# A change to a kernel

A Trainium2 kernel in raw Bass. Each change is traced through the code before it is run; then its result is given, and at the end why.

## The inputs

From the reference program:

~~~python
D_MODEL = 1024
BATCH = 1
SEQ = 128
DEPTH = 2
DEC_BATCH = 1
DEC_SEQ = 512
PAST_LEN = 128
GRID_W = 64
HEAD_DIM = 64
N_HEADS = 8
N_KV_HEADS = 2
ATTN_WIDTH = N_HEADS * HEAD_DIM
KV_WIDTH = N_KV_HEADS * HEAD_DIM
POOL_WIDTH = D_MODEL - ATTN_WIDTH
POOL_WINDOWS = (2, 4, 8, 16)
N_POOL_GROUPS = 4
POOL_GROUP_DIM = POOL_WIDTH // N_POOL_GROUPS
IN_WIDTH = ATTN_WIDTH + 2 * KV_WIDTH + POOL_WIDTH
D_FF = 2816
CONV_WIDTH = 3
Q_BLOCK = 128
ROPE_THETA = 10000.0
EPS = 1e-6
N_MOD = 6
kernel_name = 'hybrid_attn_pool_diffusion_trunk'
_drawn_inputs = setup_inputs
def setup_inputs(seed: int = 0) -> dict:
    key = jax.random.key(seed)
    ks = jax.random.split(key, 24)
    nrm = jax.random.normal
    f32 = jnp.float32
    d = D_MODEL
    return {
        'x_prompt': nrm(ks[0], (BATCH, SEQ, d), f32),
        'x_sample': nrm(ks[1], (DEC_BATCH, DEC_SEQ, d), f32),
        'cache_k': nrm(ks[2], (DEC_BATCH, DEPTH, PAST_LEN, N_KV_HEADS, HEAD_DIM), f32),
        'cache_v': nrm(ks[3], (DEC_BATCH, DEPTH, PAST_LEN, N_KV_HEADS, HEAD_DIM), f32),
        'c': nrm(ks[4], (DEC_BATCH, d), f32),
        'c_ctx': nrm(ks[5], (d,), f32),
        'w_mod': nrm(ks[6], (DEPTH, d, N_MOD * d), f32) * (0.5 * d ** -0.5),
        'b_mod': nrm(ks[7], (DEPTH, N_MOD * d), f32) * 0.01,
        'norm1_g': 1.0 + 0.05 * nrm(ks[8], (DEPTH, d), f32),
        'w_in': nrm(ks[9], (DEPTH, d, IN_WIDTH), f32) * d ** -0.5,
        'q_norm_g': 1.0 + 0.05 * nrm(ks[10], (DEPTH, HEAD_DIM), f32),
        'k_norm_g': 1.0 + 0.05 * nrm(ks[11], (DEPTH, HEAD_DIM), f32),
        'w_pool': nrm(ks[12], (DEPTH, N_POOL_GROUPS, POOL_GROUP_DIM, POOL_GROUP_DIM), f32) * POOL_GROUP_DIM ** -0.5,
        'pool_scale': 1.0 + 0.05 * nrm(ks[13], (DEPTH, POOL_WIDTH), f32),
        'w_out': nrm(ks[14], (DEPTH, d, d), f32) * d ** -0.5,
        'norm2_g': 1.0 + 0.05 * nrm(ks[15], (DEPTH, d), f32),
        'w_up': nrm(ks[16], (DEPTH, d, 2 * D_FF), f32) * d ** -0.5,
        'conv_w': nrm(ks[17], (DEPTH, CONV_WIDTH, 2 * D_FF), f32) * CONV_WIDTH ** -0.5,
        'conv_b': nrm(ks[18], (DEPTH, 2 * D_FF), f32) * 0.01,
        'w_down': nrm(ks[19], (DEPTH, D_FF, d), f32) * D_FF ** -0.5,
        'final_norm_g': 1.0 + 0.05 * nrm(ks[20], (d,), f32),
    }
def setup_inputs(seed=0):
    import zlib
    import numpy as np
    out = dict(_drawn_inputs(seed))
    spreads = {}
    factors = {'cache_k': 8.0,
     'cache_v': 6.665,
     'b_mod': 3.696,
     'q_norm_g': 8.0,
     'pool_scale': 3.926,
     'conv_b': 8.0}
    for name, (base, spread) in spreads.items():
        noise = np.random.default_rng([zlib.crc32(name.encode()), seed]).standard_normal(out[name].shape)
        drawn = base * np.exp(spread * noise) if base else spread * noise
        out[name] = __import__('jax').numpy.asarray(drawn.astype(out[name].dtype))
    for name, factor in factors.items():
        out[name] = (out[name] * factor).astype(out[name].dtype)
    return out
~~~

## The kernel

This version passes the check below. Parts that the changes do not touch are left out, as marked.

~~~python
from contextlib import ExitStack
import numpy as np
import concourse.bass as bass
from concourse import mybir
F32 = mybir.dt.float32
F32R = mybir.dt.float32r
ALU = mybir.AluOpType
ACT = mybir.ActivationFunctionType
AX_X = mybir.AxisListType.X
P = 128
HALF = P // 2
QUAD = 32
# ... lines 13 to 20 left out
    ident = np.eye(P, dtype=np.float32)
# ... lines 22 to 28 left out
    axis, second, freq = d // (2 * quarter), (d // quarter) % 2, d % quarter
# ... lines 30 to 41 left out
def build(nc, x_prompt, x_sample, cache_k, cache_v, c, c_ctx, w_mod, b_mod, norm1_g, w_in,
          q_norm_g, k_norm_g, w_pool, pool_scale, w_out, norm2_g, w_up, conv_w, conv_b,
          w_down, final_norm_g, consts, y_prompt, y_sample, new_k, new_v):
    DEPTH, D, IN_WIDTH = w_in.shape
    TP, TS = x_prompt.shape[1], x_sample.shape[1]
    T = TP + TS
    PAST = cache_k.shape[2]
    HD = cache_k.shape[4]
    KV = cache_k.shape[3] * HD
    NPOOL = w_pool.shape[1]
    AW = D - NPOOL * P
# ... lines 53 to 55 left out
    NK = D // P
    NT = T // P
    NQ = AW // P
    NF = FF // P
    NG = 2
    FG = NF // NG
    N_MOD = 6
    SCALE = float(HD) ** -0.5
    assert TP == P and TS % P == 0 and KV == P and PAST == P and NF % NG == 0
    SEG = ((0, 0, TP), (1, TP, T))
    EDGE = 3 * P
    HALVES = ((0, EDGE), (EDGE, T))
# ... lines 68 to 78 left out
    IN_U, IN_K, IN_V, IN_Q = 0, NPOOL, NPOOL + 1, NPOOL + 2
# ... lines 80 to 82 left out
    def tile_in(L):
        return L * PER_LAYER
# ... lines 85 to 93 left out
        at = 0 if b == 1 else NH // 2
# ... lines 95 to 101 left out
    GROUP_END = {end: i for i, (end, _, _) in enumerate(GROUPS)}
    with ExitStack() as ctx:
        def sb(name, shape, dt=F32, at=ctx):
            return at.enter_context(nc.sbuf_tensor(name, shape, dt))
        def sem(name):
            return ctx.enter_context(nc.semaphore(name))
# ... lines 108 to 112 left out
        mod_acc = sb("mod_acc", [P, 2, D])
# ... lines 114 to 116 left out
        ident, head_ones, ones = (cst[:, i * P:(i + 1) * P] for i in range(3))
# ... lines 118 to 120 left out
        vec = sb("vec", [P, DEPTH, 3, P])
        mod = sb("mod", [P, DEPTH, N_MOD, 2, NK])
        gain = sb("gain", [P, DEPTH, 2, 2, NK])
# ... lines 124 to 129 left out
        sq = sb("sq", [P, 2, T])
        ssum = sb("ssum", [P, T])
        v_feat = sb("v_feat", [P, T])
        prob = [sq[:, 0, :], sq[:, 1, :], v_feat[:, :]]
        small = sb("small", [P, 3, 4])
# ... lines 135 to 156 stand in the diff
            with ExitStack() as own:
                qk = sb("qk", [P, 3, T], at=own)
                k_rstd = sb("k_rstd", [P, T], at=own)
                keys = sb("keys", [P, T + PAST], at=own)
                q_st = sb("q_st", [P, NH, T], F32R, at=own)
# ... lines 162 to 168 left out
                U_W = U_S + TS + PAD
                u = sb("u", [P, NPOOL, U_W], at=own)
                tree = sb("tree", [P, 2, U_W], at=own)
            sq_place = [sq[:, 0, :], sq[:, 1, :], prob_t[:, 0, :], prob_t[:, 1, :], sq[:, 0, :]]
# ... lines 173 to 181 left out
        with ExitStack() as own:
            yout = sb("yout", [P, NT, D], at=own)
            yf = sb("yf", [P, 2, T], at=own)
# ... lines 185 to 190 stand in the diff
        V_FIN = (2, 44)
        N_ROWS = (114, 88, 52)
        assert 2 * NF == 44 and NK == 8
        def v(L, place, i, n=1):
            return vec[:, L, place[0], ds(place[1] + i, n)]
        s_const, s_rows, s_x = sem("const_loaded"), sem("rows_loaded"), [sem(f"x_loaded{b}") for b in range(5)]
        s_crow = sem("cond_rows_loaded")
        s_vec_t, s_vec = sem("vec_transposed"), sem("vec_ready")
        s_cond, s_eps = sem("cond_ready"), sem("eps_ready")
        s_xt, s_xe, s_xe_dve = sem("x_transposed"), sem("x_evacuated"), sem("x_evacuated_by_vector")
# ... lines 201 to 207 stand in the diff
        s_gain, s_mfirst = sem("gain_ready"), sem("first_used")
        s_xsq = sem("x_squares_summed")
        s_mraw = [sem(f"mod_loaded{i}") for i in range(2)]
        s_macc, s_mred, s_mod = sem("mod_accumulated"), sem("mod_reduced"), sem("mod_ready")
# ... lines 212 to 215 left out
        s_stat, s_sd, s_rstd, s_bc = sem("stat_done"), sem("std_ready"), sem("rstd_ready"), sem("rstd_spread")
        s_nt, s_hhi, s_h = sem("normed"), sem("h_hi_ready"), sem("h_ready")
# ... lines 218 to 222 left out
        s_qsq, s_qst, s_qsd, s_qrs = sem("qk_squared"), sem("qk_stat"), sem("qk_std"), sem("qk_rstd_ready")
# ... lines 224 to 231 left out
        s_upad, s_u, s_tree, s_tstep, s_pooled = sem("pads_cleared"), sem("u_ready"), sem("window_sums"), sem("tree_step"), sem("pooled")
        s_pm, s_phi, s_plo = sem("pool_mixed"), sem("pool_hi"), sem("pool_lo")
        s_qs_hi, s_qs, s_ks_hi, s_ks = sem("query_hi"), sem("query_split"), sem("key_hi"), sem("keys_split")
# ... lines 235 to 241 stand in the diff
        s_act, s_ahi, s_alo = sem("act_ready"), sem("act_hi_ready"), sem("act_lo_ready")
# ... lines 243 to 251 left out
        def mlp_chunks(L, g):
            first = L * N_MOD + 5 + 3 * g
            return [C if C < DEPTH * N_MOD else None for C in range(first, first + 3)]
        def o_place(G):
            _, b, pairs = GROUPS[G]
            at = ((G // 2 + (1 if b == 0 else 0)) % 2) * 512
            src = pair[3][:, at:at + len(pairs) * P].rearrange("p (t c) -> p t c", t=len(pairs))
# ... lines 259 to 270 left out
        def y_rest(b):
# ... lines 272 to 274 left out
            at = 512 + (Y_VECTOR.index(b) * 2 * P if b in B_TILES else 0)
# ... lines 276 to 281 stand in the diff
            return E_TILE.index(n) if n in E_TILE else None
# ... lines 283 to 294 left out
        def _(sp):
            def load_w(n, s, src, nk):
                if not isinstance(n, int) or n >= 2:
                    sp.wait_ge(s_wlo, n - 1)
                sp.dma_start(w_raw[:, s, 0:nk, :], src).then_inc(s_raw[s], 16)
            def load_mod(C, k, s):
                if C is None:
                    return
                if not isinstance(k, int) or unit(C, k) >= 2:
                    sp.wait_ge(s_macc, 2 * k + (2 * unit(C, 0) - 2))
# ... lines 305 to 323 stand in the diff
                load_w(tile_in(L) + n, n % 2, w_in_v[L][:, :, IN_COLUMN[n]:IN_COLUMN[n] + P], NK)
            def load_out(L, m):
                load_w(tile_out(L) + m, m % 2, w_out_v[L][:, :, m * P:(m + 1) * P], NK)
            for i, src in enumerate((c_ctx, c.rearrange("a d -> (a d)"))):
                sp.dma_start(cond_rows[i * NK:(i + 1) * NK, :], src.rearrange("(r c) -> r c", c=P)).then_inc(s_crow, 16)
            sp.dma_start(ident, consts[:, 0:P]).then_inc(s_const0, 16)
            sp.dma_start(fold, consts[:, n_const - P:n_const]).then_inc(s_const0, 16)
            for b in range(NT):
                src = x_prompt[0] if b == 0 else x_sample[0, (b - 1) * P:b * P, :]
                sp.dma_start(xin[:, b, :], src).then_inc(s_x[b], 16)
            load_first(0)
            for n in range(2):
# ... lines 336 to 343 stand in the diff
            for L in range(DEPTH):
                if L > 0:
                    sp.wait_ge(s_o, L * NU)
                sp.dma_start(past[:, 0, :], cache_k[0, L].rearrange("t h d -> t (h d)")).then_inc(s_past, 16)
                sp.dma_start(past[:, 1, :], cache_v[0, L].rearrange("t h d -> t (h d)")).then_inc(s_past, 16)
# ... lines 349 to 379 left out
                for g in range(NG):
                    A, B, C = mlp_chunks(L, g)
# ... lines 382 to 418 left out
        def _(pool):
# ... lines 420 to 446 left out
            pool.memset(cond_cols, 0.0).then_inc(s_c32z, 1)
            for L in range(DEPTH):
                if L > 0:
                    pool.wait_ge(s_lin, tile_in(L))
                else:
# ... lines 452 to 458 stand in the diff
                pool.wait_ge(s_upad, 3 * (L + 1))
                if L == 0:
                    pool.wait_ge(s_const, 16)
                for g in range(NPOOL):
                    pool.wait_ge(s_u, 2 * (L * NPOOL + g + 1))
                    src, lo, hi = u[:, g, :], 0, U_W
                    for r in range(g + 1):
                        left, right = (1, 0) if r == 0 else (2 ** (r - 1), 2 ** (r - 1))
                        lo, hi = lo + left, hi - right
                        dst = tree[:, r % 2, :]
# ... lines 469 to 475 left out
                        src = dst
# ... lines 477 to 524 left out
        def _(act_e):
            def hi(n, s, nk):
                act_e.wait_ge(s_raw[s], 16 * slot_loads(n, s))
                if not isinstance(n, int) or n >= 2:
                    act_e.wait_ge(s_lin, n - 1)
                act_e.activation(w_hi[:, s, 0:nk, :], w_raw[:, s, 0:nk, :], ACT.Copy).then_inc(s_whi, 1)
# ... lines 531 to 567 left out
            def norm(i, L, which, n, upd, early, after):
# ... lines 569 to 591 left out
                for k in range(NK):
                    for ci, a, b in SEG_B:
                        act_e.wait_ge(s_nt, 2 * (i * NK + k) + 1 + ci)
                        act_e.activation(in_hi[:, k, a:b], norm_t[:, k % 2, a:b], ACT.Identity,
                                         bias=mod[:, L, 3 * which, ci, k:k + 1]).then_inc(s_hhi, 1)
# ... lines 597 to 608 left out
            for src, at in ((q_norm_g, 112), (k_norm_g, 113)):
                for i in range(2):
                    act_e.dma_start(rows[at:at + 1, :, 0, i * HD:(i + 1) * HD],
                                    src.rearrange("l (r c) -> r l c", r=1)).then_inc(s_rows, 16)
            for tap, (t, at) in enumerate(V_TAP):
                act_e.dma_start(rows[at:at + 2 * NF, :, t, :],
# ... lines 615 to 620 stand in the diff
                    act_e.wait_ge(s_xsq, b - 1)
                act_e.activation(mod_raw[:, b % 2, :], xin[:, b, :],
                                 ACT.Square, accum_out=rtok[:, b:b + 1]).then_inc(s_xsq, 1)
# ... lines 624 to 657 stand in the diff
                def k_std():
                    act_e.wait_ge(s_qst, 2 * L + 1)
                    act_e.activation(k_rstd[:, :], lin[2], ACT.Sqrt, bias=eps[:, 0:1], scale=1.0 / HD).then_inc(s_qsd, 1)
                def q_std():
                    act_e.wait_ge(s_qst, 2 * L + 2)
                    act_e.activation(std_rows, pair[3][:, 0:T], ACT.Sqrt, bias=eps[:, 1:2],
                                     scale=1.0 / (HD * SCALE ** 2)).then_inc(s_qsd, 1)
                def q_hi(e, heads=(0, 1)):
                    act_e.wait_ge(s_qk, L * NE + e + 1)
                    for i in heads:
                        a = i * HALF
                        act_e.activation(q_st[a:a + HALF, 2 * (e - 1) + i, :], qk[a:a + HALF, e % 3, :],
                                         ACT.Copy).then_inc(s_qs_hi, 1)
                for n in range(N_IN):
                    N = tile_in(L) + n
                    if L == 0 and n == NK + 1:
                        act_e.wait_ge(s_second, NK)
# ... lines 675 to 699 stand in the diff
                        act_e.wait_ge(s_vt, L + 1)
# ... lines 701 to 721 left out
                for g in range(NPOOL):
                    act_e.wait_ge(s_pm, L * NPOOL + g + 1)
                    act_e.activation(in_hi[:, NQ + g, :], pooled_place[g], ACT.Copy,
                                     scale=v(L, V_PS, g)).then_inc(s_phi, 1)
# ... lines 726 to 837 left out
        def _(dve):
# ... lines 839 to 846 left out
            def lo(n, s, nk):
                dve.wait_ge(s_whi, n + 1)
                if isinstance(n, int) and n in OWN:
                    hi_, lo_ = own_place(n)
                    dve.tensor_tensor(lo_, w_raw[:, s, 0:nk, :], hi_.bitcast(F32), ALU.subtract).then_inc(s_wlo, 1)
                    return
                dve.tensor_tensor(w_lo[:, s, 0:nk, :], w_raw[:, s, 0:nk, :], w_hi[:, s, 0:nk, :].bitcast(F32),
                                  ALU.subtract).then_inc(s_wlo, 1)
# ... lines 855 to 987 left out
            def residual(N, s, L, ch, m):
                dve.wait_ge(s_lin, N + 1)
                for ci, a, b in SEG:
                    ins = dve.scalar_tensor_tensor(out=x[:, m, a:b], in0=lin[s][:, a:b],
                                                   scalar=mod[:, L, ch, ci, m:m + 1], in1=x[:, m, a:b],
                                                   op0=ALU.mult, op1=ALU.add)
                ins.then_inc(s_xupd, 1)
            for k in XE_VECTOR:
                dve.wait_ge(s_xt, k + 1)
                dve.tensor_copy(x[:, k, :], pair[k % 2][:, 0:T]).then_inc(s_xe_dve, 1)
# ... lines 998 to 1038 stand in the diff
                    dve.reciprocal(k_rstd[:, :], k_rstd[:, :]).then_inc(s_qrs, 1)
                    dve.wait_ge(s_qrs, 2 * L + 1)
                    dve.wait_ge(s_free, L * (N_IN - NPOOL) + 1)
                    for d, a, b in ((keys[:, 0:TP], 0, TP), (keys[:, TP + PAST:], TP, T)):
                        ins = dve.scalar_tensor_tensor(out=d, in0=qk[:, 0, a:b], scalar=v(L, V_KG, 0),
# ... lines 1044 to 1079 left out
                for n in range(N_IN):
                    N = tile_in(L) + n
                    dve.wait_ge(s_lin, N + 1)
                    if n < NPOOL:
                        if n == 0:
                            dve.wait_ge(s_upad, 3 * (L + 1))
# ... lines 1086 to 1091 stand in the diff
                        pool_low(0)
                    if L == 0 or n > 0:
                        lo(N + 2, n % 2, NK)
                    if e_of(n - 1) == 0:
                        k_norm()
# ... lines 1097 to 1102 stand in the diff
                                dve.wait_ge(s_ks_hi, (L * 2 + g) * 2 + 1)
                                own = slice(g * HALF, (g + 1) * HALF)
                                dve.tensor_tensor(k_lo[a:a + HALF, g, :], keys[own, :], k_hi[own, g, :].bitcast(F32),
                                                  ALU.subtract).then_inc(s_ks, 1)
                    if IN_Q < n < N_IN - 1:
# ... lines 1108 to 1167 left out
                for g in range(NG):
                    base = tile_up(L, g)
                    A, B, C = mlp_chunks(L, g)
# ... lines 1171 to 1225 left out
            i, last = 2 * DEPTH, tile_down(DEPTH - 1, NG - 1) + NK - 2
# ... lines 1227 to 1248 left out
            dve.wait_ge(s_ye7, 1)
# ... lines 1250 to 1282 stand in the diff
                    for s in range(2):
                        ins = product(lin[s], w_hi[:, s, k, :], rhs_lo[:, k, :], False, k == nk - 1)
                        if k == nk - 1:
                            ins.then_inc(s_lin, 1)
# ... lines 1287 to 1411 left out
            def keep_busy(n, dst=pair[2][:, 0:P]):
                for _ in range(n):
                    pe.matmul(dst, ident, ident, start=True, stop=True)
# ... lines 1415 to 1428 left out
            def y_transpose_b(m):
# ... lines 1430 to 1434 left out
                for t, b in enumerate(part(2 * DEPTH, 1)[2]):
                    dst = pair[2][:, t * P:(t + 1) * P] if m == NK - 2 else y_rest(b)
                    ins = pe.transpose(dst, yf[:, m % 2, b * P:(b + 1) * P], ident)
                ins.then_inc(s_yt7, 1)
            y_hooks = {(0, 0): lambda: y_transpose(NK - 3), (0, 6): y_transpose_a, (1, 8): lambda: y_transpose_b(NK - 2)}
# ... lines 1440 to 1462 stand in the diff
                    ins = pe.matmul(pair[3][j * QUAD:(j + 1) * QUAD, 512:1024], cond_cols[:, k, :],
                                    second_place[k % 2][:, j * 512:(j + 1) * 512], start=k == 0, stop=k == NK - 1)
                ins.then_inc(s_second, 1)
            pe.wait_ge(s_const0, 16 * 2)
# ... lines 1467 to 1470 left out
            def x_emptied(k):
                if k in XE_SCALAR:
                    pe.wait_ge(s_xe, XE_SCALAR.index(k) + 1)
                else:
                    pe.wait_ge(s_xe_dve, XE_VECTOR.index(k) + 1)
            for k in range(NK):
                if k >= 2:
                    x_emptied(k - 2)
                for b in range(NT):
                    if k == 0:
# ... lines 1481 to 1499 stand in the diff
            def q_stats(L):
                pe.wait_ge(s_qsq, (L + 1) * NE)
                if L == 0:
                    pe.wait_ge(s_mod, 4)
# ... lines 1504 to 1508 left out
            def q_turned(L):
                pe.wait_ge(s_qsd, 2 * L + 2)
                for b in range(NT):
                    ins = pe.transpose(pair[3][:, b * P:(b + 1) * P], std_rows[:, b * P:(b + 1) * P], ident)
# ... lines 1513 to 1531 stand in the diff
                                False)
                for n in range(3, N_IN):
                    if n - 2 < IN_K:
                        pe.wait_ge(s_u, 2 * (L * NPOOL + n - 1))
                    else:
                        pe.wait_ge(s_free, L * (N_IN - NPOOL) + n - 1 - IN_K)
                    def second_turned(k):
                        if k == NK // 2:
                            pe.wait_ge(s_srow, 1)
# ... lines 1541 to 1547 stand in the diff
                        mod_second(n - 2)
                        if n == NK:
                            mod_second(n - 1)
                    if n == IN_Q:
# ... lines 1552 to 1680 left out
                for g in range(NG):
                    base = tile_up(L, g)
                    A, B, C = mlp_chunks(L, g)
# ... lines 1684 to 1722 left out
def kernel(**inputs):
# ... lines 1724 to 1736 left out
    for name, a in arrays.items():
        args.append(nc.dram_tensor(name, a.shape, _mybir.dt.from_np(a.dtype), kind="ExternalInput").ap())
    outs = [(b, s, d), (db, ds_, d), (b, depth, s, kvh, hd), (b, depth, s, kvh, hd)]
    for i, shape in enumerate(outs):
        args.append(nc.dram_tensor(f"out_{i}_dram", shape, _mybir.dt.float32, kind="ExternalOutput").ap())
# ... lines 1742 to 1744 left out
~~~

## The check

Each version is built for the chip and then run in the instruction-level simulator with its race detector on. The run must end, and the outputs must be finite and agree with the reference within bounds. A version can fail by a data race, a semaphore race, a deadlock, NaN or inf, wrong values, a read of memory that it has not written, or a refusal by the build. The simulator fills memory that was never written with NaN and refuses most reads of bytes that still belong to an earlier tile.

## Change 1, to the kernel above

~~~diff
--- before.py
+++ after.py
@@ -135,22 +135,29 @@
         rtok = sb("rtok", [P, NT])
         rq = sb("rq", [P, 2, NQ * NT * 2])
         cond_cols = ssum[:, 0:NK * QUAD].rearrange("p (k r) -> p k r", k=NK)
-        first_rows = mod_acc[:, 1, :].rearrange("p (s c) -> p s c", s=2)
+        first_rows = v_feat[:, 0:4 * P].rearrange("p (s c) -> p s c", s=2)
         first_gain = sb("first_gain", [P, NK])
-        first_sum = sb("first_sum", [P, 2, 4, 2])
+        first_sum = sb("first_sum", [P, 2, 2, 2])
+        shift_out = sb("shift_out", [P, 2, 2])
         second_place = [t[:, :, :].rearrange("p s d -> p (s d)") for t in (mod_raw, mod_acc)]
         second_rows = mod_acc[:, 0, 0:512]
         Y_SCALAR, Y_VECTOR = [1, 4], [0, 2, 3]
-        XE_SCALAR, XE_VECTOR = [4, 6], [0, 1, 2, 3, 5, 7]
+        XE_SCALAR, XE_VECTOR = [4, 6, 7], [0, 1, 2, 3, 5]
         with ExitStack() as inputs:
-            in_hi = sb("in_hi", [P, NK, T], F32R, at=inputs)
-            in_lo = sb("in_lo", [P, NK, T], F32R, at=inputs)
+            TX = T + 2
+            in_hi_x = sb("in_hi", [P, NK, TX], F32R, at=inputs)
+            in_lo_x = sb("in_lo", [P, NK, TX], F32R, at=inputs)
+            in_hi, in_lo = in_hi_x[:, :, 0:T], in_lo_x[:, :, 0:T]
             with ExitStack() as own:
                 xin = sb("xin", [P, NT, D], at=own)
                 rows = sb("rows", [P, DEPTH, 3, P], at=own)
                 cond_rows = sb("cond_rows", [2 * NK, P], at=own)
-                N_FIRST = 3
-                w_first = sb("w_first", [P, N_FIRST, 2, NK, 2 * P], at=own)
+                N_FIRST = 2 * (NK // 2)
+                BLOCK = NK * 2 * P
+                w_first = sb("w_first", [P, 5 * BLOCK], at=own)
+                first_at = [0, BLOCK, 2 * BLOCK, 4 * BLOCK, 0, 5 * BLOCK // 2]
+                first_place = [w_first[:, a:a + BLOCK].rearrange("p (i n) -> p i n", i=NK) for a in first_at] + \
+                    [xin[:, 2 * i:2 * i + 2, :].rearrange("p b (i n) -> p (b i) n", i=NK // 2) for i in range(2)]
                 xhat = xin[:, :, :].rearrange("p b d -> p (b d)").rearrange("p (k t) -> p k t", k=NK)
             with ExitStack() as own:
                 norm_t = sb("norm_t", [P, 2, T], at=own)
@@ -185,6 +192,8 @@
         pair = [ctx.enter_context(nc.psum_tensor(f"pair{i}", [P, 2 * 512], F32)) for i in range(4)]
         LIN0 = 512 - EDGE
         lin = [pair[i][:, LIN0:LIN0 + T] for i in range(4)]
+        lin_x = [pair[i][:, LIN0:LIN0 + TX] for i in range(2)]
+        HALVES_X = ((0, EDGE), (EDGE, TX))
         MODP = 832
         V_BMOD, V_CONVB, V_N1, V_N2, V_PS, V_QG, V_KG = (0, 0), (0, 48), (0, 92), (0, 100), (0, 108), (0, 112), (0, 113)
         V_TAP = ((1, 0), (1, NF * 2), (2, 0))
@@ -201,7 +210,8 @@
         s_c32, s_c32z = sem("cond_columns_ready"), sem("cond_columns_cleared")
         s_frow, s_fcol, s_fmod = sem("first_rows_copied"), sem("first_columns_done"), sem("first_feature_ready")
         s_fgain, s_fsum = sem("first_gain_ready"), sem("first_columns_summed")
-        s_xhat = sem("x_scaled")
+        s_shift, s_shift_hi = sem("shift_split"), sem("shift_hi")
+        s_shift_out = sem("shift_columns_copied")
         s_raw = [sem(f"w_loaded{i}") for i in range(2)]
         s_whi, s_wlo = sem("w_hi_ready"), sem("w_lo_ready")
         s_lin, s_free = sem("lin_done"), sem("lin_free")
@@ -235,7 +245,7 @@
         s_qp_hi, s_qp = sem("late_query_hi"), sem("late_query_split")
         Q_POOL, Q_OWN = NQ - 1, [e for e in range(1, NQ + 1) if e != NQ - 1]
         NS = len(Q_OWN)
-        s_first, s_const0 = [sem(f"first_loaded{i}") for i in range(8)], sem("ident_loaded")
+        s_first, s_const0 = [sem(f"first_loaded{i}") for i in range(N_FIRST)], sem("ident_loaded")
         s_s, s_max, s_neg, s_exp, s_rec, s_prob = sem("scores_done"), sem("max_ready"), sem("neg_max_ready"), sem("exp_done"), sem("reciprocal_ready"), sem("prob_ready")
         s_pt, s_pte, s_o, s_ohi, s_olo = sem("prob_transposed"), sem("prob_t_ready"), sem("head_done"), sem("o_hi"), sem("o_lo")
         s_ctr, s_tap, s_silu = sem("conv_centre"), sem("conv_tap"), sem("silu_ready")
@@ -276,6 +286,9 @@
             return pair[2][:, at:at + n_rest(b) * P]
         def n_rest(b):
             return NK - n_copied(b)
+        def first_bank(f):
+            p = pair[2] if f < NK // 2 else pair[3]
+            return p[:, f % 2 * 2 * P:(f % 2 + 1) * 2 * P]
         def up_result(g, j, s):
             return lin[2 + s if g == 0 and isinstance(j, int) and j == 1 else s]
         def e_of(n):
@@ -305,19 +318,19 @@
                 L, ch = C // N_MOD, C % N_MOD
                 sp.dma_start(mod_raw[:, s, :], w_mod[L, ds(k * P, P), ch * D:(ch + 1) * D]).then_inc(s_mraw[s], 16)
             def load_first(f):
-                if f >= N_FIRST:
-                    sp.wait_ge(s_mfirst, f - N_FIRST + 1)
-                for h in range(2):
-                    for ch in range(2):
-                        src = w_mod[0][h * D // 2:(h + 1) * D // 2, ch * D + f * 2 * P:ch * D + (f + 1) * 2 * P]
-                        sp.dma_start(w_first[:, f % N_FIRST, ch, h * NK // 2:(h + 1) * NK // 2, :],
-                                     src.rearrange("(i p) n -> p i n", p=P)).then_inc(s_first[2 * f + h], 16)
+                if f == 4:
+                    sp.wait_ge(s_mfirst, 1)
+                elif f == 5:
+                    sp.wait_ge(s_mfirst, 3)
+                elif f == 6:
+                    sp.wait_ge(s_h, 2 * NK)
+                ch, at = (1, f) if f < NK // 2 else (0, f - NK // 2)
+                src = w_mod[0][:, ch * D + at * 2 * P:ch * D + (at + 1) * 2 * P]
+                sp.dma_start(first_place[f], src.rearrange("(i p) n -> p i n", p=P)).then_inc(s_first[f], 16)
             def load_second(k):
                 if k == 0:
                     sp.wait_ge(s_xsq, NT)
-                elif k == 1:
-                    sp.wait_ge(s_fcol, NK // 2)
-                else:
+                elif k > 1:
                     sp.wait_ge(s_second, k - 1)
                 sp.dma_start(second_place[k % 2], w_mod[0, k * P:(k + 1) * P, 2 * D:4 * D]).then_inc(s_sld[k % 2], 16)
             def load_in(L, n):
@@ -336,8 +349,12 @@
                 load_in(0, n)
             for f in range(1, NK // 2):
                 load_first(f)
-            for n in range(2, 4):
-                load_in(0, n)
+            load_in(0, 2)
+            load_first(4)
+            load_first(5)
+            load_in(0, 3)
+            load_first(6)
+            load_first(7)
             sp.dma_start(cst[:, P:n_const - P], consts[:, P:n_const - P]).then_inc(s_const, 16)
             load_second(0)
             load_second(1)
@@ -452,7 +469,7 @@
                     pool.wait_ge(s_mfirst, NK // 2)
                     pool.wait_ge(s_sd, 1)
                     pool.wait_ge(s_xt, NK)
-                    pool.wait_ge(s_vec, DEPTH)
+                    pool.wait_ge(s_vec, DEPTH + 1)
                 for at in (0, U_P + TP, U_S + TS):
                     pool.memset(u[:, :, at:at + PAD], 0.0).then_inc(s_upad, 1)
                 done = L * sum(range(1, NPOOL + 1))
@@ -615,6 +632,7 @@
                                 conv_w[:, tap, :].rearrange("l (r c) -> r l c", c=P)).then_inc(s_rows, 16)
             for L in range(DEPTH):
                 act_e.dma_start(rows[44:44 + NK, L, 2, :], final_norm_g.rearrange("(r c) -> r c", c=P)).then_inc(s_rows, 16)
+            act_e.preload_act_table(ACT.Sqrt)
             for b in range(NT):
                 act_e.wait_ge(s_x[b], 16)
                 if b >= 2:
@@ -624,34 +642,40 @@
             act_e.wait_ge(s_eps, 2)
             act_e.wait_ge(s_xsq, NT)
             act_e.activation(rtok[:, :], rtok[:, :], ACT.Sqrt, bias=eps[:, 0:1], scale=1.0 / D).then_inc(s_sd, 1)
-            for k in XE_SCALAR:
+            def x_copy(k):
                 act_e.wait_ge(s_xt, k + 1)
                 act_e.activation(x[:, k, :], pair[k % 2][:, 0:T], ACT.Copy).then_inc(s_xe, 1)
+            def first_row(f):
+                act_e.wait_ge(s_mfirst, f + 1)
+                if f >= 2:
+                    act_e.wait_ge(s_fcol, f - 1)
+                act_e.activation(first_rows[:, f % 2, :], first_bank(f), ACT.Copy).then_inc(s_frow, 1)
+            def columns(L, tiles):
+                act_e.wait_ge(s_vec_t, L + 2)
+                for t in tiles:
+                    ins = act_e.activation(vec[:, L, t, 0:N_ROWS[t]], pair[2][:, 512 + t * P:512 + t * P + N_ROWS[t]],
+                                           ACT.Copy)
+                ins.then_inc(s_vec, 1)
+            first_row(0)
+            x_copy(XE_SCALAR[0])
+            columns(0, (0,))
             hi(0, 0, NK)
+            x_copy(XE_SCALAR[1])
+            x_copy(XE_SCALAR[2])
+            hi(1, 1, NK)
+            first_row(1)
             for k in range(NK):
-                if k == 0 or k % 2 == 1 and k + 1 < NK:
-                    f = (k + 1) // 2
-                    act_e.wait_ge(s_mfirst, f + 1)
-                    if f >= 2:
-                        act_e.wait_ge(s_fcol, f - 1)
-                    act_e.activation(first_rows[:, f % 2, :], pair[2][:, f % 2 * 512:(f % 2 + 1) * 512], ACT.Copy).then_inc(s_frow, 1)
-                if k == 0:
-                    for L in range(DEPTH):
-                        act_e.wait_ge(s_vec_t, L + 2)
-                        for t in range(3):
-                            ins = act_e.activation(vec[:, L, t, 0:N_ROWS[t]], pair[L][:, t * P:t * P + N_ROWS[t]], ACT.Copy)
-                        ins.then_inc(s_vec, 1)
-                    hi(1, 1, NK)
                 act_e.wait_ge(*((s_fmod, k + 1) if k < NK - 1 else (s_gain, 1)))
-                act_e.wait_ge(s_xhat, k + 1)
-                if k >= 2:
-                    act_e.wait_ge(s_h, 2 * (k - 1))
+                act_e.wait_ge(s_nt, 2 * (k + 1))
                 for ci, a, b in SEG:
-                    act_e.activation(sq[:, k % 2, a:b], xhat[:, k, a:b], ACT.Identity,
-                                     scale=gain[:, 0, 0, ci, k:k + 1],
-                                     bias=mod[:, 0, 0, ci, k:k + 1]).then_inc(s_nt, 1)
-                act_e.wait_ge(s_nt, 2 * (k + 1))
-                act_e.activation(in_hi[:, k, :], sq[:, k % 2, :], ACT.Copy).then_inc(s_hhi, 2)
+                    act_e.activation(in_hi[:, k, a:b], xhat[:, k, a:b], ACT.Copy,
+                                     scale=gain[:, 0, 0, ci, k:k + 1]).then_inc(s_hhi, 1)
+                if k == 1:
+                    columns(0, (1, 2))
+                if k in (2, 4):
+                    first_row(k // 2 + 1)
+                if k == 6:
+                    columns(1, range(3))
             for L in range(DEPTH):
                 if L == 0:
                     hi_own(tile_in(L) + 2)
@@ -675,25 +699,50 @@
                         act_e.activation(second_rows, pair[3][:, 512:1024], ACT.Copy).then_inc(s_srow, 1)
                     act_e.wait_ge(s_lin, N + 1)
                     e = e_of(n)
+                    shifted = L == 0 and n >= IN_K
+                    if shifted:
+                        columns_ = pair[n % 2][:, LIN0 + T:LIN0 + TX]
+                        act_e.activation(shift_out[:, 0, :], columns_, ACT.Copy).then_inc(s_shift_out, 1)
+                        if n >= IN_Q:
+                            act_e.activation(shift_out[:, 1, :], columns_, ACT.Copy,
+                                             scale=v(L, V_QG, 0)).then_inc(s_shift_out, 1)
+                        act_e.wait_ge(s_shift_out, n - IN_K + 1 + max(0, n - IN_Q + 1))
+                    def evict(dst, func, own=0):
+                        for ci, a, b in SEG:
+                            ins = act_e.activation(dst[:, a:b], lin[n % 2][:, a:b], func,
+                                                   bias=shift_out[:, own, ci:ci + 1],
+                                                   scale=v(L, V_QG, 0) if own else 1.0)
+                        return ins
                     if e is not None:
                         E = L * NE + e
                         if e == NQ:
                             act_e.wait_ge(s_qst, 2 * L + 1)
                         elif L > 0:
                             act_e.wait_ge(s_stat, 2 * L)
-                        act_e.activation(sq_place[e], lin[n % 2], ACT.Square).then_inc(s_qsq, 1)
+                        (evict(sq_place[e], ACT.Square) if shifted else
+                         act_e.activation(sq_place[e], lin[n % 2], ACT.Square)).then_inc(s_qsq, 1)
                         if e == 3:
                             act_e.wait_ge(s_kn, L + 1)
                         elif e > 3:
                             act_e.wait_ge(s_qs, 2 * (L * NS + e - 3))
-                        if e == 0:
+                        if shifted:
+                            evict(qk[:, e % 3, :], ACT.Identity, int(e > 0)).then_inc(s_free, 1)
+                        elif e == 0:
                             act_e.activation(qk[:, 0, :], lin[n % 2], ACT.Copy).then_inc(s_free, 1)
                         else:
                             act_e.activation(qk[:, e % 3, :], lin[n % 2], ACT.Copy, scale=v(L, V_QG, 0)).then_inc(s_free, 1)
                     elif n == IN_V:
-                        act_e.activation(v_feat[:, :], lin[n % 2], ACT.Copy).then_inc(s_free, 1)
+                        (evict(v_feat[:, :], ACT.Identity) if shifted else
+                         act_e.activation(v_feat[:, :], lin[n % 2], ACT.Copy)).then_inc(s_free, 1)
                     if N + 2 not in OWN:
                         hi(N + 2, n % 2, NK)
+                    if L == 0 and n in (1, 2):
+                        for f in range(2 * n + 2, 2 * n + 4):
+                            first_row(f)
+                    if L == 0 and n == 2:
+                        act_e.wait_ge(s_mod, 2)
+                        act_e.activation(in_hi_x[:, :, T:TX], mod[:, 0, 0, :, :].rearrange("p c k -> p k c"),
+                                         ACT.Copy).then_inc(s_shift_hi, 1)
                     if n == IN_K + 1:
                         k_std()
                     if n == IN_Q + 1:
@@ -998,41 +1047,52 @@
                 if k == XE_VECTOR[3]:
                     dve.wait_ge(s_sd, 1)
                     dve.reciprocal(rtok[:, :], rtok[:, :]).then_inc(s_rstd, 1)
+            lo(0, 0, NK)
             def scaled_x(k):
                 if k in XE_SCALAR:
                     dve.wait_ge(s_xe, XE_SCALAR.index(k) + 1)
                 else:
                     dve.wait_ge(s_xe_dve, XE_VECTOR.index(k) + 1)
-                dve.tensor_tensor(xhat[:, k, :], x[:, k, :], lin[3], ALU.mult).then_inc(s_xhat, 1)
+                dve.tensor_tensor(xhat[:, k, :], x[:, k, :], lin[3], ALU.mult).then_inc(s_nt, 2)
             def first_mod(f):
                 dve.wait_ge(s_fcol, f + 1)
-                part = pair[2][:, f % 2 * 512:(f % 2 + 1) * 512].rearrange("p (t j r) -> p t r j", t=4, j=4)
+                part = first_bank(f).rearrange("p (t j r) -> p t r j", t=2, j=4)
                 dve.tensor_reduce(first_sum[:, f % 2, :, :], part[:, :, 0:2, :], AX_X, ALU.add).then_inc(s_fsum, 1)
                 dve.wait_ge(s_fsum, f + 1)
-                for m in (2 * f, 2 * f + 1):
-                    ins = dve.tensor_scalar(mod[:, 0, 0, :, m], first_sum[:, f % 2, m % 2, :], v(0, V_BMOD, m), None, ALU.add)
-                    if m == NK - 1:
-                        ins.then_inc(s_mod, 2)
-                    dve.tensor_scalar(gain[:, 0, 0, :, m], first_sum[:, f % 2, 2 + m % 2, :], v(0, V_N1, m),
-                                      first_gain[:, m:m + 1], ALU.mult, ALU.add)\
-                       .then_inc(*((s_fmod, 1) if m < NK - 1 else (s_gain, 1)))
-            dve.wait_ge(s_bc, 1)
-            for k in range(2):
-                scaled_x(k)
-            lo(0, 0, NK)
+                for t in range(2):
+                    if f < NK // 2:
+                        m = 2 * f + t
+                        dve.tensor_scalar(gain[:, 0, 0, :, m], first_sum[:, f % 2, t, :], v(0, V_N1, m),
+                                          first_gain[:, m:m + 1], ALU.mult, ALU.add)\
+                           .then_inc(*((s_fmod, 1) if m < NK - 1 else (s_gain, 1)))
+                    else:
+                        m = 2 * f + t - NK
+                        ins = dve.tensor_scalar(mod[:, 0, 0, :, m], first_sum[:, f % 2, t, :], v(0, V_BMOD, m), None, ALU.add)
+                        if m == NK - 1:
+                            ins.then_inc(s_mod, 2)
+            def shift_low():
+                dve.wait_ge(s_shift_hi, 1)
+                dve.tensor_tensor(in_lo_x[:, :, T:TX], mod[:, 0, 0, :, :].rearrange("p c k -> p k c"),
+                                  in_hi_x[:, :, T:TX].bitcast(F32), ALU.subtract).then_inc(s_shift, 1)
             dve.wait_ge(s_vec, 1)
             dve.scalar_tensor_tensor(out=first_gain[:, :], in0=v(0, V_BMOD, NK, NK), scalar=1.0, in1=v(0, V_N1, 0, NK),
                                      op0=ALU.add, op1=ALU.mult).then_inc(s_fgain, 1)
             dve.wait_ge(s_fgain, 1)
             first_mod(0)
+            dve.wait_ge(s_bc, 1)
+            scaled_x(0)
             lo(1, 1, NK)
+            scaled_x(1)
             for k in range(NK):
+                for ci, a, b in SEG:
+                    dve.wait_ge(s_hhi, 2 * k + 1 + ci)
+                    dve.scalar_tensor_tensor(out=in_lo[:, k, a:b], in0=xhat[:, k, a:b], scalar=gain[:, 0, 0, ci, k:k + 1],
+                                             in1=in_hi[:, k, a:b].bitcast(F32), op0=ALU.mult,
+                                             op1=ALU.subtract).then_inc(s_h, 1)
+                if k % 2 == 0 and k // 2 + 1 < NK // 2:
+                    first_mod(k // 2 + 1)
                 if k + 2 < NK:
                     scaled_x(k + 2)
-                if k % 2 == 1 and k + 1 < NK:
-                    first_mod((k + 1) // 2)
-                dve.wait_ge(s_hhi, 2 * (k + 1))
-                dve.tensor_tensor(in_lo[:, k, :], sq[:, k % 2, :], in_hi[:, k, :].bitcast(F32), ALU.subtract).then_inc(s_h, 2)
             for L in range(DEPTH):
                 def k_norm():
                     dve.wait_ge(s_qsd, 2 * L + 1)
@@ -1086,6 +1146,9 @@
                         src = lin[2 if n == 2 else n % 2]
                         dve.tensor_copy(u[:, n, U_P:U_P + TP], src[:, 0:TP]).then_inc(s_u, 1)
                         dve.tensor_copy(u[:, n, U_S:U_S + TS], src[:, TP:T]).then_inc(s_u, 1)
+                    if L == 0 and n == 2:
+                        first_mod(4)
+                        first_mod(5)
                     if n >= IN_Q:
                         shuffle(e_of(n))
                     if n == N_IN - 1:
@@ -1097,6 +1160,10 @@
                         shuffle(0)
                     if 2 <= n < 2 + NPOOL:
                         window_end(n - 2)
+                    if L == 0 and n == 2:
+                        first_mod(6)
+                        first_mod(7)
+                        shift_low()
                     if n == IN_Q + 1:
                         for g in range(KV // HD):
                             for i, a in enumerate((g * HALF, (1 - g) * HALF)):
@@ -1250,33 +1317,33 @@
             scaled(Y_VECTOR[2])
         @block.tensor
         def _(pe):
-            def split_matmul(dst, s, k, rhs_hi, rhs_lo, kk, first, last):
+            def split_matmul(dst, s, k, rhs_hi, rhs_lo, kk, first, last, halves=HALVES):
                 passes = ((w_hi, rhs_hi), (w_hi, rhs_lo), (w_lo, rhs_hi))
                 for r, (w, rhs) in enumerate(passes):
-                    for a, e in HALVES:
+                    for a, e in halves:
                         ins = pe.matmul(dst[:, a:e], w[:, s, k, :], rhs[:, kk, a:e],
                                         start=first and r == 0, stop=last and r == 2)
                 return ins
-            def linear(n, s, nk, rhs_hi, rhs_lo, dst=None, wait_k=None, order=None):
+            def linear(n, s, nk, rhs_hi, rhs_lo, dst=None, wait_k=None, order=None, halves=HALVES):
                 pe.wait_ge(s_wlo, n + 1)
                 order = list(order or range(nk))
                 for k in order:
                     if wait_k is not None:
                         wait_k(k)
-                    ins = split_matmul(lin[s] if dst is None else dst, s, k, rhs_hi, rhs_lo, k, k == order[0], k == order[-1])
+                    ins = split_matmul(lin[s] if dst is None else dst, s, k, rhs_hi, rhs_lo, k, k == order[0], k == order[-1],
+                                       halves)
                 ins.then_inc(s_lin, 1)
             def product(dst, w, rhs, start, stop, halves=HALVES):
                 for a, e in halves:
                     ins = pe.matmul(dst[:, a:e], w, rhs[:, a:e], start=start, stop=stop)
                 return ins
-            def linear_pair(n, nk, rhs_hi, rhs_lo, wait_hi, wait_lo, ahead, between):
+            def linear_pair(n, nk, rhs_hi, rhs_lo, wait_hi, wait_lo, between):
                 for k in range(nk):
-                    ahead(k)
-                    if k == 0:
-                        pe.wait_ge(s_wlo, n + 2)
                     wait_hi(k)
                     for s in range(2):
                         product(lin[s], w_hi[:, s, k, :], rhs_hi[:, k, :], k == 0, False)
+                        if k == 0:
+                            pe.wait_ge(s_wlo, n + s + 1)
                         product(lin[s], w_lo[:, s, k, :], rhs_hi[:, k, :], False, False)
                     between(k)
                     wait_lo(k)
@@ -1440,23 +1507,32 @@
             def h_wait(i):
                 return (lambda k: pe.wait_ge(s_hhi, 2 * (i * NK + k + 1)),
                         lambda k: pe.wait_ge(s_h, 2 * (i * NK + k + 1)))
-            def first_bank(f):
-                return pair[2][:, f % 2 * 512:(f % 2 + 1) * 512]
-            def first_sums(f, h):
-                pe.wait_ge(s_first[2 * f + h], 16 * 2)
-                if f >= 2 and h == 0:
+            def first_sums(f):
+                pe.wait_ge(s_first[f], 16)
+                if f == NK // 2:
+                    pe.wait_ge(s_nt, 2 * NK)
+                if f >= 2:
                     pe.wait_ge(s_fsum, f - 1)
-                for i in range(4):
-                    ins = pe.matmul(first_bank(f)[i * QUAD:(i + 1) * QUAD, :].rearrange("p (c n) -> p c n", c=2),
-                                    cond_cols[:, 4 * h + i, :], w_first[:, f % N_FIRST, :, 4 * h + i, :],
-                                    start=h == 0, stop=h == 1)
-                if h == 1:
-                    ins.then_inc(s_mfirst, 1)
+                for k in range(NK):
+                    i = k % 4
+                    ins = pe.matmul(first_bank(f)[i * QUAD:(i + 1) * QUAD, :], cond_cols[:, k, :], first_place[f][:, k, :],
+                                    start=k < 4, stop=k >= 4)
+                ins.then_inc(s_mfirst, 1)
             def first_columns(f):
                 pe.wait_ge(s_frow, f + 1)
-                for t in range(4):
+                for t in range(2):
                     ins = pe.transpose(first_bank(f)[:, t * P:(t + 1) * P], first_rows[:, f % 2, t * P:(t + 1) * P], ident)
                 ins.then_inc(s_fcol, 1)
+            N_ROW_DMAS = 5 + 4 + 3 + DEPTH
+            def rows_turned(L):
+                if L == 0:
+                    pe.wait_ge(s_rows, 16 * N_ROW_DMAS)
+                else:
+                    pe.wait_ge(s_vec, 2)
+                for t in range(3):
+                    ins = pe.transpose(pair[2][:, 512 + t * P:512 + t * P + N_ROWS[t]], rows[0:N_ROWS[t], L, t, :],
+                                       ident[0:N_ROWS[t], 0:N_ROWS[t]])
+                ins.then_inc(s_vec_t, 1)
             def mod_second(k):
                 pe.wait_ge(s_sld[k % 2], 16 * (k // 2 + 1))
                 for j in range(4):
@@ -1481,19 +1557,15 @@
                         pe.wait_ge(s_x[b], 16)
                     ins = pe.transpose(pair[k % 2][:, b * P:(b + 1) * P], xin[:, b, k * P:(k + 1) * P], ident)
                 ins.then_inc(s_xt, 1)
+                if k == 3:
+                    first_sums(0)
+                if k == 4:
+                    rows_turned(0)
+                if k == 5:
+                    first_columns(0)
             pe.wait_ge(s_rstd, 1)
             spread_tiles(range(NT)).then_inc(s_bc, 1)
-            for h in range(2):
-                first_sums(0, h)
-            N_ROW_DMAS = 5 + 4 + 3 + DEPTH
-            pe.wait_ge(s_rows, 16 * N_ROW_DMAS)
-            for L in range(DEPTH):
-                x_emptied(NK - 2 + L)
-                for t in range(3):
-                    ins = pe.transpose(pair[L][:, t * P:t * P + N_ROWS[t]], rows[0:N_ROWS[t], L, t, :],
-                                       ident[0:N_ROWS[t], 0:N_ROWS[t]])
-                ins.then_inc(s_vec_t, 1)
-            first_columns(0)
+            first_sums(1)
             def k_stat(L):
                 pe.wait_ge(s_qsq, L * NE + 1)
                 product(lin[2], head_ones, sq_place[0], True, True).then_inc(s_qst, 1)
@@ -1513,19 +1585,23 @@
                 ins.then_inc(s_qturn, 1)
             for L in range(DEPTH):
                 if L == 0:
-                    pe.wait_ge(s_vec, DEPTH)
-                    keep_busy(6, pair[0][:, 0:P])
-                    def first_ahead(k):
-                        f = k // 2 + 1 if k % 2 == 0 else k // 2 + 2
-                        if k == 0:
-                            first_sums(1, 0)
-                        if f < NK // 2:
-                            first_sums(f, 1 if k % 2 == 0 else 0)
+                    x_emptied(NK - 2)
+                    x_emptied(NK - 1)
+                    keep_busy(3, pair[0][:, 0:P])
                     def first_between(k):
                         if k % 2 == 0 and k // 2 + 1 < NK // 2:
                             first_columns(k // 2 + 1)
-                    linear_pair(tile_in(L), NK, in_hi, in_lo, *h_wait(2 * L), first_ahead, first_between)
+                        if k in (1, 3):
+                            first_sums((k + 3) // 2)
+                        if k == 5:
+                            rows_turned(1)
+                    linear_pair(tile_in(L), NK, in_hi, in_lo, *h_wait(2 * L), first_between)
+                    first_sums(4)
+                    first_sums(5)
+                    pe.wait_ge(s_vec, DEPTH + 1)
                     linear_third(tile_in(L) + 2, NK, in_hi, in_lo, lin[2])
+                    first_columns(4)
+                    first_columns(5)
                     mod_second(0)
                 else:
                     first_three(2 * L, tile_in(L), [(w_hi[:, s, :, :], w_lo[:, s, :, :]) for s in range(2)] + [w_third_in],
@@ -1541,7 +1617,20 @@
                             for t in range(4):
                                 ins = pe.transpose(pair[3][:, 512 + t * P:512 + (t + 1) * P], second_rows[:, t * P:(t + 1) * P], ident)
                             ins.then_inc(s_st, 1)
-                    linear(tile_in(L) + n, n % 2, NK, in_hi, in_lo, wait_k=second_turned if L == 0 and n == NK + 1 else None)
+                    def shift_sums(k):
+                        if k == 3:
+                            first_sums(6)
+                            first_sums(7)
+                        if k == 6:
+                            first_columns(6)
+                            first_columns(7)
+                    if L == 0 and n >= IN_K:
+                        if n == IN_K:
+                            pe.wait_ge(s_shift, 1)
+                        linear(tile_in(L) + n, n % 2, NK, in_hi_x, in_lo_x, dst=lin_x[n % 2],
+                               wait_k=second_turned if n == NK + 1 else None, halves=HALVES_X)
+                    else:
+                        linear(tile_in(L) + n, n % 2, NK, in_hi, in_lo, wait_k=shift_sums if L == 0 else None)
                     if n == IN_K + 1:
                         k_stat(L)
                     if L == 0 and n <= NK:
~~~

### Trace

1. Hunks in order.
 - Buffers: `first_rows` moves from `mod_acc[:,1,:]` to `v_feat[:,0:512]`. `first_sum` shrinks and `shift_out` is new. `XE_SCALAR` gains 7. `in_hi_x`/`in_lo_x` are two columns wider per k. `w_first` becomes 5*BLOCK with `first_at`. Places 6 and 7 lie in `xin`.
 - PSUM views: `lin_x`, `HALVES_X`, `first_bank` (pair[2] or pair[3], columns 0:512).
 - Semaphores: `s_xhat` goes; `s_shift`, `s_shift_hi`, `s_shift_out` arrive; `s_first` has N_FIRST = 8.
 - SP: `load_first` per f, `load_second(1)` without its `s_fcol` wait, new load order.
 - Pool: `s_vec` wait becomes DEPTH+1.
 - Scalar: table preload, `x_copy`, `first_row`, `columns`, direct `in_hi` from xhat, shifted evictions.
 - Vector: `lo(0)` moves, `s_nt` counted by `scaled_x`, `first_mod` on two tiles, `shift_low`.
 - Tensor: `halves` arguments, `linear_pair` without `ahead`, `first_sums`, `rows_turned`, `shift_sums`.

2. The algebra. Previously h = xhat*gain + shift went into the products. Now h = xhat*gain, and two extra columns hold mod[:,0,0,c,k]. W·shift lands in columns T, T+1 and is added as a bias at eviction. Does every product with a shift get it? `shifted = L == 0 and n >= IN_K`, with IN_K = NPOOL = 4. Tiles n = 0..3 are the pool inputs u; they use plain `in_hi`, and `dve.tensor_copy(u[:, n, ...], src)` adds no shift. The pool tree is a window sum, and whether it yields a plain mean or a mean minus the centre is in left-out lines. If the pooled feature is `mean - u`, a constant per segment cancels, except at edges if the count is fixed. No printed line adds a shift for u, so the design relies on that cancellation.

3. Does the cancellation hold at the edges? Pads `U_P + TP` and `U_S + TS` are cleared to 0, so edge windows sum fewer tokens. The window-end handling, `window_end(n - 2)`, is in left-out lines; with count-corrected means minus the centre the constant cancels exactly. The diff changes neither `window_end` nor the Pool loop. Nothing printed decides this; a deliberate restriction to `n >= IN_K` fits a mean-minus-self pool, and no printed line contradicts it.

4. Space. w_first before: 3*2*8*256*4 = 49152 B; now 5*2048*4 = 40960 B. The inputs grow by 2*8*2*4 = 128 B. The own scope shrinks, and it overlays another scope. Space closes.

5. `first_at` = [0, 2048, 4096, 8192, 0, 5120]. f=3 covers 8192..10240; f=4 covers 0..2048, over f=0, waits `s_mfirst` 1. f=5 covers 5120..7168: f=2 holds 4096..6144, so it waits `s_mfirst` 3, meaning f=0,1,2 done in order. f=6, 7 in xin[0:4] need xhat dead: `s_h` 2*NK = 16 says the Vector engine has read all xhat after `s_hhi`, so the Scalar engine has too. Are the places still w_first's bytes by then? The own stack after it holds norm_t, and the qk/keys/u scope starts at the same offset. u of L=0 has its pads cleared by Pool after `s_mfirst >= 4`, `s_sd`, `s_xt`, and lives from n=0 on, while `w_first` places 4, 5 are used after `s_mfirst` 4.

6. Does u overlay the places of f=4, 5 and xin? Order inside own: xin 5*1024*4 = 20480 B, rows 2*3*128*4 = 3072, cond_rows 512, w_first from 24064 to 65024. f=4 is at 24064..32256, f=5 at 44544..52736, and the hole 32256..44544 is 12288 B (f=1 and half of f=2). f=3's 56832..65024 is free after `s_mfirst` 4. The other scope: qk 3*640*4 = 7680, k_rstd 2560 to 10240, keys 768*4 = 3072 to 13312, q_st NH*2560 = 20480 to 33792 (NH=8), then left-out buffers, then u (4 * about 690 * 4, near 11 KiB) and tree (near 5.5 KiB). The gap in `first_at` at 7168..10240 looks laid out so that u falls outside the live blocks. Lines 162 to 168 and the nesting are left out.

7. `s_vec` wait. `columns` is called for (0,(0,)), (0,(1,2)) and (1,range(3)): three increments, so DEPTH+1 = 3. rows_turned(1) waits `s_vec` 2, which guards pair[2][:,512:896]. `s_vec_t` waits L+2: 2 for L=0 and 3 for L=1, so one earlier turn (the condition rows) counts 1. Counts close.

8. PSUM banks. first_bank(f<4) is bank 0 of pair[2]; rows_turned is bank 1 of pair[2]. pair[2] bank 0: first_sums(f) writes columns f%2*256 with `start=k < 4`, clearing bits of the bank's quadrant. The other half may hold finished sums or transposes: bits only, data stays. Within one call, k<4 goes to quadrant k, then k>=4 accumulates; calls do not interleave. Concurrent access: first_sums(1) follows first_columns(0) while the Vector engine reads the same bank. `first_mod(0)` reads pair[2][:,0:256] after `s_fcol` 1; first_sums(1) is issued after `s_rstd` and the spread, and writes [256:512] of the same bank without any `s_fsum` wait, because `if f >= 2` skips f=1.

9. Is that ordered? first_sums(1) waits `s_first[1]` 16 and, earlier on the same queue, `s_rstd` 1. The Vector engine issues the reciprocal at XE_VECTOR[3], before `first_mod(0)`. So after `s_rstd`, Tensor runs spread_tiles then first_sums(1), while the Vector engine goes on with the last copy, `lo(0)`, `s_vec` 1, first_gain, and first_mod(0)'s tensor_reduce of the same bank, all quadrants. Nothing between them orders a Tensor write to bank 0 of pair[2] against that read: `dve.wait_ge(s_fcol, 1)` only needs first_columns(0). The PSUM page of the Trainium skill says a TensorE write and a VectorE read of one bank and quadrant at once collide even at disjoint columns.

10. Did the earlier code face the same? Its first_bank(f) was f%2*512, so successive f used different banks, and waiting on `s_fsum` f-1 sufficed. The new layout puts f and f+1 in one bank while keeping that wait. Likewise first_sums(2) at k=1 waits `s_fsum` 1 but first_row(1) and first_mod(1) read that bank: first_columns(1) at k=0 has waited `s_frow` 2, yet first_mod(1)'s reduce of columns 256:512 (after `s_fcol` 2) is unordered with first_sums(2), whose wait is only `s_fsum` 1. Tensor waits before it, `wait_hi(1)` and `wait_lo(0)`: `s_h` 2 precedes first_mod(1) on the Vector engine; `s_hhi` 4 needs gain from m=1 and xhat 1, both before first_mod(1). Nothing holds it back.

11. Does the check count that as a race? Bytes are disjoint, columns 0:256 against 256:512. A detector by bytes would miss it; the check lists a PSUM bank conflict among data races. Simultaneity depends on timing: first_mod(1) is issued after `s_h` 2 and the `s_fcol` 2 that precedes first_sums(2) by only some matmuls, so an overlap is quite possible.

12. Remaining places. `shift_out` is rewritten per n after the previous evictions on the same queue, with `s_shift_out` waits n-3+max(0,n-5): 1, 2, 4, 6, matching. `lin_x` ends at 128+642 = 770, below MODP 832. The second half is 258 columns, in bank 1. `shift_low` and `s_shift` precede n = IN_K. `v_feat` as first_rows ends with first_columns(7) at n=3, before IN_V's eviction. These close.

13. Weighing. Values and counts hold as far as printed. The weak point is pair[2] bank 0 (and pair[3] bank 0 for f = 4 to 7), where Tensor writes f+1 while first_mod(f) reads with no wait between. The bytes never meet, so failure hinges on bank-level accounting. The pool tiles' missing shift rests on unseen lines. A pass is somewhat more likely than not, with the bank conflict as the leading risk.

Verdict before the run: it passes the check (chance of passing: 56 in 100).

### Result

The version failed with a data race.

~~~text
PsumBankConflict: PSUM bank conflict (core 0): DVE READ(pair2) and the earlier PE WRITE(pair2) both use PSUM bank 4, partitions 0-31, and nothing orders them: the earlier instruction is PE instruction #64 and engine DVE is only synchronized with PE instructions through #44.
Prior Instruction I-6185 :  PE Matmult out=[dt.float32@pair2_set+256:[[1024, 32], [1, 256]]] in=[dt.float32@w_first_set+3072:[[10240, 128], [1, 256]], dt.float32@ssum_set+128:[[640, 128], [1, 32]]] start_tensor_calc=False stop_tensor_calc=True tile_size=(128, 32) tile_position=(0, 0) 
Current Instruction I-2931 : DVE TensorReduce wait:S[first_columns_done]>=1 out=[dt.float32@first_sum_set:[[8, 128], [1, 4]]] in=[dt.float32@pair2_set:[[1024, 128], [128, 2], [1, 2], [32, 4]]] op=AluOpType.add axis=AxisListType.X  update:S[first_columns_summed]++1
~~~

## Trying a fix

Step 9 found it: `first_sums(1)`, the PE write at pair2+256, is unordered with `first_mod(0)`, the TensorReduce; step 10 gives the wait that change 1 left short. Later blocks need `s_fsum`, and pairs 4, 5 and 6, 7 need each stage finished before the next reads or writes their bank.

~~~diff
--- before.py
+++ after.py
@@ -647,5 +647,5 @@
                 act_e.activation(x[:, k, :], pair[k % 2][:, 0:T], ACT.Copy).then_inc(s_xe, 1)
             def first_row(f):
-                act_e.wait_ge(s_mfirst, f + 1)
+                act_e.wait_ge(s_mfirst, f + 1 if f < NK // 2 else f - f % 2 + 2)
                 if f >= 2:
                     act_e.wait_ge(s_fcol, f - 1)
@@ -1056,5 +1056,5 @@
                 dve.tensor_tensor(xhat[:, k, :], x[:, k, :], lin[3], ALU.mult).then_inc(s_nt, 2)
             def first_mod(f):
-                dve.wait_ge(s_fcol, f + 1)
+                dve.wait_ge(s_fcol, f + 1 if f < NK // 2 else f - f % 2 + 2)
                 part = first_bank(f).rearrange("p (t j r) -> p t r j", t=2, j=4)
                 dve.tensor_reduce(first_sum[:, f % 2, :, :], part[:, :, 0:2, :], AX_X, ALU.add).then_inc(s_fsum, 1)
@@ -1512,6 +1512,6 @@
                 if f == NK // 2:
                     pe.wait_ge(s_nt, 2 * NK)
-                if f >= 2:
-                    pe.wait_ge(s_fsum, f - 1)
+                if f > 0:
+                    pe.wait_ge(s_fsum, f if f < NK // 2 else f - f % 2)
                 for k in range(NK):
                     i = k % 4
@@ -1520,5 +1520,5 @@
                 ins.then_inc(s_mfirst, 1)
             def first_columns(f):
-                pe.wait_ge(s_frow, f + 1)
+                pe.wait_ge(s_frow, f + 1 if f < NK // 2 else f - f % 2 + 2)
                 for t in range(2):
                     ins = pe.transpose(first_bank(f)[:, t * P:(t + 1) * P], first_rows[:, f % 2, t * P:(t + 1) * P], ident)
~~~

For f below 4 each sum now waits for the previous reduction; blocks 4 to 7 move by pairs through sums, rows, columns and reductions. Every awaited increment is issued before its waiter can block it: `first_sums(6)` needs `s_fsum` 6, and both column sets precede it. No count or space changes. The main risk is a hidden second fault, likely where `u` overlays `w_first`, or in the unseen pool algebra. Chance of passing: 68 in 100.

The patched version failed with a data race.

~~~text
RaceCondition: Single-core race (core 0)
WRITE(shift_out) without proper synchronization with prior op READ(shift_out) which is Activation instruction #66, but this WRITE is only synchronized with Activation instructions through #63.
Prior Instruction I-1302 : ACT Activation out=[dt.float32@qk_set:[[1920, 128], [1, 128]]] in=[dt.float32@pair0_set+128:[[1024, 128], [1, 128]], dt.float32@shift_out_set:[[4, 128], [1, 1]], 1, 0] func=ActivationFunctionType.Identity 
Current Instruction I-1308 : ACT Activation wait:S[lin_done]>=6 out=[dt.float32@shift_out_set:[[4, 128], [1, 2]]] in=[dt.float32@pair1_set+768:[[1024, 128], [1, 2]], 0, 1, 0] func=ActivationFunctionType.Copy  update:S[shift_columns_copied]++1
~~~

### A second try, on top of the first

The run shows no PSUM conflict now: the first try's fault is gone and a fault it hid shows. The `wait:S[lin_done]>=6` instruction is the `shift_out[:, 0, :]` copy at n = 5. Instruction #66, the 128-column Identity with bias from `shift_out`, is `evict(qk[:, e % 3, :], ...)` at n = 4. Change 1 reuses `shift_out` for each n, yet waits only on its copies, never on their last readers, so step 12's queue order is too little. The eviction ends with `s_free`: n = 4 makes it 1, so the last one before n makes it n - IN_K. Waiting for that count before the first copy covers both slots, the Square readers issued earlier, and every later n. It keeps the single buffer.

~~~diff
--- before.py
+++ after.py
@@ -702,4 +702,6 @@
                     shifted = L == 0 and n >= IN_K
                     if shifted:
+                        if n > IN_K:
+                            act_e.wait_ge(s_free, n - IN_K)
                         columns_ = pair[n % 2][:, LIN0 + T:LIN0 + TX]
                         act_e.activation(shift_out[:, 0, :], columns_, ACT.Copy).then_inc(s_shift_out, 1)
~~~

Each rewrite of `shift_out` now follows completion of all earlier evictions. The wait cannot block forever, since its increment comes from the same queue's preceding tile: the counts needed are 1 at n = 5 and 2 at n = 6. No space or increment changes. The risk left is a further fault past n = 5, or wrong values if the left-out pool code does not cancel the shift; the other reused buffers printed appear guarded. Chance of passing: 72 in 100.

The patched version passed the check.

The run confirms that the four staged waits and the `s_free` wait leave no fault the check finds; it tests no wait alone, and the patched version was not run on a chip. The patch cures both faults. It gives up overlap: `first_sums(f)` beside `first_mod(f - 1)` for f = 1 to 3 and f = 6, the stages within each later pair, and a `shift_out` copy beside the previous eviction. A second `shift_out` slot per tile parity would be another place, though each rewrite would still have to follow the evictions two tiles back.

## Why change 1 failed

The rule that decides the first fault goes by bank and quadrant, not bytes; it comes from the message and from the PSUM page of the Trainium skill. Before the change `f % 2 * 512` put successive f in different banks, so `s_fsum` at f - 1 covered the previous user of the same bank. With f and f + 1 in one bank, each access of one block must be ordered against the other block's accesses from another engine. A chip is exposed too: that page measured `PSUM_COLLISION` for overlapping accesses, disjoint columns included.

The second fault has its own rule. For the check, a buffer rewritten on the engine that reads it still has to be ordered after the completion of its last reader; a wait on its own copies, made before those reads, does not cover them. `shift_out` is new in the change, so no earlier line protected it. Whether a chip would overwrite the bias too early was not shown.

The trace in hindsight. Steps 8 and 9 reached the pair of accesses, the missing `s_fsum` wait for f = 1 and the skill's rule. Step 11 then said "A detector by bytes would miss it", and step 13 leaned on "The bytes never meet". Nothing supported a detector by bytes: the rule in step 9 goes by bank and quadrant. Step 11's words that "the check lists" a bank conflict are not borne out, since the printed check says only "a data race"; the result shows that such a conflict counts as one. Its appeal to "Simultaneity" was beside the point, because the message objects that "nothing orders them", whatever the timing.

Step 10's second pair, `first_sums(2)` against `first_mod(1)`, was not reported by a run; the patched version orders it with `s_fsum` 2. Step 12 passed `shift_out` as rewritten "after the previous evictions on the same queue" and counted only `s_shift_out`, which none of those evictions increments; the first try's run refuted that. Step 9 alone should have decided the forecast.

To carry over. When a change packs two alternating PSUM results into one bank, recheck every pair of accesses that two engines make to that bank and quadrant: a reuse wait on `s_fsum` at f - 1 that starts at f = 2 leaves f = 1 unordered and is here one short at f = 2, 3 and 6, and disjoint columns do not help. For a reused SBUF buffer that compute instructions read and write, wait on the completion of its last reader, or on something ordered after that, even when reader and writer share a queue; there an explicit drain serves too.
